# A change to a kernel

A Trainium2 kernel in raw Bass. Each change is traced through the code before it is run; then its result is given, and at the end why.

## The inputs

From the reference program:

~~~python
D_MODEL = 1024
BATCH = 1
SEQ = 256
DEPTH = 1
D_FF = 2816
F_GROUPS = 4
F_GROUP_CH = 128
F_WIDTH = F_GROUPS * F_GROUP_CH
DA_HEADS = 4
DA_HEAD_DIM = 64
DA_V_DIM = 2 * DA_HEAD_DIM
QK_WIDTH = DA_HEADS * 2 * DA_HEAD_DIM
V_WIDTH = DA_HEADS * DA_V_DIM
GATE_WIDTH = 2 * D_MODEL
IN_WIDTH = F_WIDTH + 2 * QK_WIDTH + V_WIDTH + GATE_WIDTH
REL_BUCKETS = 32
REL_MAX_DIST = 128
Q_BLOCK = 128
NORM_EPS = 1e-6
SUBLN_EPS = 1e-5
DEPTH_2 = 2
CHUNK = 64
N_A_LAYERS = DEPTH_2 // 2
N_B_LAYERS = DEPTH_2 - N_A_LAYERS
A_WIDTH = 2 * D_MODEL
A_GROUP_LEN = 128
A_HEAD_CH = 128
A_HEADS = A_WIDTH // A_HEAD_CH
B_HEAD_DIM = 64
B_HEADS = D_MODEL // B_HEAD_DIM
B_WIDTH = B_HEADS * B_HEAD_DIM
B_PREV_CHUNKS = 8
B_BAND = (B_PREV_CHUNKS + 1) * CHUNK
B_LEFT_PAD = B_PREV_CHUNKS * CHUNK
REL_CLIP = 256
N_REL = 2 * REL_CLIP + 1
EPS = 1e-6
NEG_INF = -1e30
_drawn_inputs = setup_inputs
def setup_inputs(seed=0):
    out = dict(first_inputs(seed))
    for name, value in second_inputs(seed + 1).items():
        if name != "x":
            out[name + "_2"] = value
    return out
def setup_inputs(seed=0):
    import zlib
    import numpy as np
    out = dict(_drawn_inputs(seed))
    spreads = {}
    factors = {'ffn1_norm': 4.879,
     'mix_norm': 2.947,
     'lambda_k1': 8.0,
     'lambda_q2': 8.0,
     'subln_g': 7.006,
     'ffn2_norm': 6.946,
     'a_norm_g_2': 3.753,
     'a_ln_g_2': 8.0,
     'a_ln_b_2': 8.0,
     'kv_norm_g_2': 8.0,
     'b_norm_g_2': 8.0,
     'final_norm_g_2': 2.843}
    for name, (base, spread) in spreads.items():
        noise = np.random.default_rng([zlib.crc32(name.encode()), seed]).standard_normal(out[name].shape)
        drawn = base * np.exp(spread * noise) if base else spread * noise
        out[name] = __import__('jax').numpy.asarray(drawn.astype(out[name].dtype))
    for name, factor in factors.items():
        out[name] = (out[name] * factor).astype(out[name].dtype)
    return out
~~~

## The kernel

This version passes the check below. Parts that the changes do not touch are left out, as marked.

~~~python
import itertools
from contextlib import ExitStack
import numpy as np
import concourse.bass as bass
from concourse import mybir
from concourse.alu_op_type import AluOpType as ALU
P = 128
TOK = 256
NT = TOK // P
D = 1024
KD = D // P
BC = 256
FF = 2816
NF = FF // BC
HEADS1, VDIM1, DH = 4, 128, 64
# ... lines 16 to 22 left out
N_FROM = [1, 2, 3, 4, 5, 6, 7, 8, 12, 16, 23, 32, 46, 64, 91]
BUCKETS = list(range(15, -1, -1)) + list(range(17, 32))
STEPS = [1 - n for n in N_FROM[::-1]] + N_FROM
NSTEP = len(STEPS)
# ... lines 27 to 42 left out
BLOCKS += [("chunk", k, i) for k, i in (("v", 0), ("v", 1), ("k", 0), ("q", 0), ("z", 0), ("k", 1), ("q", 1), ("v", 2), ("v", 3),
                                        ("k", 2), ("q", 2), ("z", 1), ("k", 3), ("q", 3), ("z", 2), ("z", 3),
                                        ("bout", 0), ("bout", 1), ("bout", 2), ("bout", 3))]
# ... lines 46 to 51 stand in the diff
    _of_slot[_n % NRAW] += 32 if _b[1] == "yab" else 16
    LANDED.append(_of_slot[_n % NRAW])
H0 = {"ffn1": 0, "gates": 11, "ffn2": 15, "gmlp": 26, "chunk": 34}
# ... lines 55 to 66 left out
RS_COL = {("norm", g, t): (32 + 2 * g + t, 1) for g in (0, 1) for t in range(NT)}
RS_COL |= {("head", 0): (74, 4), ("head", 1): (74, 4)}
RS_COL |= {("norm", 2, t): (36 + t, 1) for t in range(NT)}
RS_COL |= {(what, t): (c + t, 1) for t in range(NT) for what, c in (("first", 104), ("pair", 106))}
# ... lines 71 to 77 stand in the diff
def squares_done(g, t):
# ... lines 79 to 91 stand in the diff
    "pair0": "pairs of blocks multiplied for token tile 0", "pair_silu": "first gate of the second layer, tile 0",
    "pair_h": "and its h",
    "acc_end": "banks of ACC that TensorE has ended (3 a phase; the last one, at the end its last half, counts in used)",
    "end_gain": "halves of the last gain in banks", "end_xg": "last norm: a half row of X times the gain",
    "end_row": "and times the power", "end_q": "quarters of the last half row", "end_var": "all but the last quarter row in its variance",
# ... lines 97 to 134 left out
def build(nc, T, out):
    f32, f32r, i32 = mybir.dt.float32, mybir.dt.float32r, mybir.dt.int32
    ACT, AX = mybir.ActivationFunctionType, mybir.AxisListType
    ctx = ExitStack()
    with ctx:
        KB = 1024
        cursor = [-(-nc.sbuf_base // 64) * 64]
        def at(name, cols, dt, offset):
            return nc.alloc_sbuf_tensor_at(name, [P, cols], dt, offset=offset)
# ... lines 144 to 149 left out
        RAW = [sb(f"raw{s}", KD * BC) for s in range(NRAW)]
        HI_ALL, LO_ALL = sb("hi", NHL * KD * BC, f32r), sb("lo", NHL * KD * BC, f32r)
        HI, LO = ([a[:, s * KD * BC:(s + 1) * KD * BC] for s in range(NHL)] for a in (HI_ALL, LO_ALL))
        X = sb("residual", NT * D)
        XN = sb("xn", NT * D)
        xn1 = cursor[0] - 4 * D
        HH_LAST, HL_LAST = at("h_hi_last", 512, f32r, xn1), at("h_lo_last", 512, f32r, xn1 + 2 * KB)
# ... lines 157 to 163 stand in the diff
        IDENT = sb("ident", P)
        ST = sb("stats", 112)
        HALF = sb("minus_half", 4)
        r0 = region(16 * KB)
        XK_ALL = at("xTk", 2 * KD * TOK, f32r, r0)
# ... lines 169 to 172 left out
        a0 = region(44 * KB)
# ... lines 174 to 179 left out
        PT1 = [at("attnT_a", 512, f32, a0 + 23 * KB), at("attnT_b", 512, f32, a0 + 25 * KB)]
        SUBG = at("subln", VDIM1, f32, a0 + 27 * KB)
        LQ = at("lambda_in", 4 * DH, f32, a0 + 27 * KB + 512)
        REL = at("rel", NT * TOK, f32, a0 + 29 * KB)
        FTS = REL
# ... lines 185 to 194 stand in the diff
        VL = [at(f"v_ln{b}", 512, f32, a0 + 8 * KB + 2 * b * KB) for b in range(2)]
        MX = at("mixed", 512, f32, a0 + 12 * KB)
        BST = at("v_stats", NT * 4 * 6, f32, a0 + 14 * KB)
        WG, WU = at("wide_gate", 512, f32, a0 + 20 * KB), at("wide_up", 512, f32, a0 + 22 * KB)
# ... lines 199 to 201 left out
        HH2 = [at(f"h_hi_c{b}", 512, f32r, a0 + (28 + 2 * b) * KB) for b in range(2)]
        HL2 = [at(f"h_lo_c{b}", 512, f32r, a0 + (32 + 2 * b) * KB) for b in range(2)]
        KT2, QT2 = SB, GAIN[0][:, 0:512]
        G, U, M, R = [ctx.enter_context(nc.psum_tensor(n, [P, 512], f32)) for n in ("pG", "pU", "pM", "pR")]
# ... lines 206 to 211 stand in the diff
            return ap.rearrange("p (a c) -> p a c", a=a)
        def fbc(ap, n):
            return ap.unsqueeze(2).broadcast_to([ap.shape[0], ap.shape[1], n])
# ... lines 215 to 225 left out
                ("chunk", "q"): (w_qz, 0), ("chunk", "z"): (w_qz, 4)}
        ROWS = {("ffn1", "down"): T["ffn1_wd"][0], ("gates", "wout"): T["w_out"][0], ("ffn2", "down"): T["ffn2_wd"][0],
                ("gmlp", "aout"): T["a_w_out_2"][0], ("chunk", "bout"): T["b_w_out_2"][0]}
# ... lines 229 to 238 stand in the diff
                sp.dma_start(dst[:, 4:8, :], cols_of(T["w_attn_out"][0], i)).then_inc(full[s], 16)
            elif (ph, kind) in ROWS:
                dst = RAW[s][:, :].rearrange("p (r c) -> p r c", r=2)
                sp.dma_start(dst, rows_of(ROWS[ph, kind], i)).then_inc(full[s], 16)
            else:
                w, j = COLS[ph, kind]
                sp.dma_start(v3(RAW[s][:, :], KD), cols_of(w, j + i)).then_inc(full[s], 16)
        def load_half(sp, n, half):
            w, j = COLS[BLOCKS[n][:2]]
# ... lines 248 to 278 stand in the diff
            if quarter == 3:
                op.then_inc(S["lo"], 1)
        def lo_half(dve, n, half):
            if half == 0:
                dve.wait_ge(S["hi"], n + 1)
            c = slice(half * KD * BC // 2, (half + 1) * KD * BC // 2)
# ... lines 285 to 295 stand in the diff
            if n > 1:
                sp.wait_ge(S["xn"], rows_done(n - 2, 1))
            sp.dma_start(GAIN[n % 2][:, :], w.partition_broadcast(P)).then_inc(S[f"gain{n % 2}"], 16)
        def to_features(pe, n, bank, x, k0=0, nk=KD, half_way=0, other=None, first_half=None, other_free=None):
            wh, wl = v3(HI[n % NHL][:, :], KD), v3(LO[n % NHL][:, :], KD)
            for f in range(2):
# ... lines 302 to 304 left out
                for k in range(nk):
                    if half_way and f == 0 and k == nk // 2:
                        pe.wait_ge(S["xt_lo"], half_way)
# ... lines 308 to 331 left out
        def to_tokens(pe, n, bank, x, tiles=range(NT), half_way=0, ks=range(KD)):
            wh, wl = v3(HI[n % NHL][:, :], KD), v3(LO[n % NHL][:, :], KD)
            for t in tiles:
                o = bank[:, t * BC:(t + 1) * BC]
                for k in ks:
                    if half_way and k == KD // 2:
                        pe.wait_ge(S["xt_lo"], half_way)
                    xh, xl = (v3(x[c][:, :], KD)[:, k, t * P:(t + 1) * P] for c in range(2))
                    pe.matmul(o, xh, wh[:, k, :], start=(k == 0), stop=False)
                    pe.matmul(o, xh, wl[:, k, :], start=False, stop=False)
                    end = pe.matmul(o, xl, wh[:, k, :], start=False, stop=(k == KD - 1))
            return end
        def pair_to_tokens(pe, n, bank, x, t, half_way=0, ks=range(KD)):
# ... lines 345 to 347 left out
            for k in ks:
                if half_way and k == KD // 2:
                    pe.wait_ge(S["xt_lo"], half_way)
# ... lines 351 to 361 left out
        def contract_part(pe, ph, i, t, halves=(0, 1), rs=range(2)):
# ... lines 363 to 403 left out
        def transposes(pe, q, t):
            g = q if q < 3 else q + 1
            for half in range(2):
# ... lines 407 to 411 left out
                end.then_inc(S["xt_ps"], 1)
        def busy(pe, n):
            for _ in range(n):
                pe.matmul(ACC[2][:, 0:P], IDENT[:, :], IDENT[:, :], start=True, stop=True)
        def first_block(pe, n, bank, t, ks):
            for k in ks:
# ... lines 418 to 461 stand in the diff
            gate, up = ("ffn1", "gate", i), ("ffn1", "up", i)
            if i - 1 in WIDE1:
                free = [summed(("ffn1", "up", i - 1), f) for f in range(2)]
# ... lines 465 to 470 left out
        def pe_ffn(pe, ph, q, after=None):
            for i in range(NF):
# ... lines 473 to 480 left out
                if i == 0:
                    pe.wait_ge(S["silu"], H0[ph])
                    pe.wait_ge(S["xt_lo"], 4 * q + 1)
# ... lines 484 to 486 left out
                    pair_to_tokens(pe, n, G, XT, 0, ks=range(6, KD)).then_inc(S["pair0"], 1)
                    pe.wait_ge(S["xt_lo"], 4 * q + 3)
                    pair_to_tokens(pe, n, U, XT, 1, half_way=4 * q + 4).then_inc(S["used"], 2)
                else:
                    if ph == "ffn1":
                        if i == NF - 1:
                            wide_to_features(pe, (ph, "gate", i), (G, U), [summed((ph, "up", i - 1), f) for f in range(2)])
                        else:
                            pe.wait_ge(S["silu"], H0[ph] + i)
                            to_features(pe, n, G, XT).then_inc(S["used"], 1)
# ... lines 497 to 513 left out
                    if ph == "ffn1" and i == NF - 1:
                        to_features(pe, n + 1, G, XT, other=U, other_free=summed((ph, "gate", i), 1)).then_inc(S["used"], 1)
                    elif ph == "ffn1":
                        to_features(pe, n + 1, U, XT).then_inc(S["used"], 1)
# ... lines 518 to 676 left out
        def one_to_tokens(pe, n, bank, place, t, ks=range(KD)):
# ... lines 678 to 866 left out
        def square(act, g, t, c):
            act.activation(SA[:, :] if (t, c) == (1, 0) else XN[:, half_row(t, c)], X[:, half_row(t, c)], ACT.Square,
                           scale=D ** -0.5,
                           accum_out=ST[:, 4 * g + 2 * t + c:4 * g + 2 * t + c + 1]).then_inc(S["ssq"], 1)
        def variance(dve, g, t):
            dve.wait_ge(S["ssq"], squares_done(g, t))
            c = RS_COL["norm", g, t][0]
            k = 4 * g + 2 * t
            dve.tensor_scalar(ST[:, c:c + 1], ST[:, k:k + 1], ST[:, k + 1:k + 2], 1e-6, ALU.add,
                              ALU.add).then_inc(S["var"], 1)
        def power(pool, what):
            c, w = RS_COL[what]
            pool.wait_ge(S["var"], RS_ORDER.index(what) + 1)
            pool.tensor_tensor(ST[:, c:c + w], ST[:, c:c + w], HALF[:, 0:w], ALU.pow).then_inc(S["rsqrt"], 1)
        def power_first(pool, t):
            pool.wait_ge(S["var"], RS_ORDER.index(("first", t)) + 1)
            pool.tensor_tensor(ST[:, 104 + t:105 + t], ST[:, 38 + 2 * t:39 + 2 * t], HALF[:, 0:1],
                               ALU.pow).then_inc(S["rsqrt"], 1)
        def rows(dve, g, t, dst, rstd_of=None):
# ... lines 886 to 888 left out
            dve.wait_ge(S[f"gain{g % 2}"], 16 * (g // 2 + 1))
# ... lines 890 to 893 left out
        def add_acc(dve, t, c, scale):
            dve.scalar_tensor_tensor(out=X[:, half_row(t, c)], in0=ACC[2 * t + c][:, :], scalar=scale,
                                     in1=X[:, half_row(t, c)], op0=ALU.mult, op1=ALU.add).then_inc(S["res"], 1)
        def xt_dst(x, b):
            t, half = b // 2, b % 2
            return v3(x[:, :], KD)[:, 4 * half:4 * half + 4, t * P:(t + 1) * P]
        def xt_hi(act, q, x, b):
            act.wait_ge(S["xt_ps"], 4 * q + b + 1)
            act.activation(xt_dst(x[0], b), v3(xt_bank(q, b)[:, :], 4), ACT.Copy).then_inc(S["xt_hi"], 1)
        def xt_lo(dve, q, x, b):
            dve.wait_ge(S["xt_hi"], 4 * q + b + 1)
            dve.tensor_tensor(xt_dst(x[1], b), v3(xt_bank(q, b)[:, :], 4), xt_dst(x[0], b).bitcast(f32),
                              ALU.subtract).then_inc(S["xt_lo"], 1)
# ... lines 907 to 915 stand in the diff
            dve.wait_ge(S["rb"], b // 2 + 1)
            dve.wait_ge(S[f"xf{b}"], 1)
            dve.tensor_tensor(normed(b), xf(b), RB[b // 2].unsqueeze(1).broadcast_to([P, 4, P]), ALU.mult).then_inc(S["xn"], 1)
        def xt_hi_first(act, b):
            act.wait_ge(S["xn"], b + 1)
            act.activation(xt_dst(XT[0], b), normed(b), ACT.Copy).then_inc(S["xt_hi"], 1)
        def xt_lo_first(dve, b):
            dve.wait_ge(S["xt_hi"], b + 1)
            dve.tensor_tensor(xt_dst(XT[1], b), normed(b), xt_dst(XT[0], b).bitcast(f32), ALU.subtract).then_inc(S["xt_lo"], 1)
        def h_hi(act, ph, i):
# ... lines 926 to 930 left out
            if ph in ("ffn1", "ffn2") and i == 0:
                act.wait_ge(S["hT"], 1 if ph == "ffn1" else 2)
                act.activation(HH[:, :], M[:, :], ACT.Copy).then_inc(S["hh"], 1)
# ... lines 934 to 937 left out
            act.activation(h_parts(ph, i)[0][:, :], H[:, :], ACT.Copy).then_inc(S["hh"], 1)
        LAST = D + 512
        def act_end(act):
            act.wait_ge(S["gain1"], 16 * 4)
            for c, bank in enumerate((G, U)):
                act.activation(bank[:, :], GAIN[1][:, c * 512:(c + 1) * 512], ACT.Copy).then_inc(S["end_gain"], 1)
# ... lines 944 to 946 left out
            for n, k in enumerate((31, 108)):
                act.wait_ge(S["res"], 19 + n + 1)
                cols = slice(LAST + n * BC, LAST + (n + 1) * BC)
                act.activation(XN[:, cols], X[:, cols], ACT.Square, scale=D ** -0.5,
                               accum_out=ST[:, k:k + 1]).then_inc(S["ssq"], 1)
            k = RS_COL["norm", 7, 1][0]
            act.wait_ge(S["rsqrt"], RS_ORDER.index(("norm", 7, 1)) + 1)
            act.wait_ge(S["end_xg"], 1)
            o = XN[:, half_row(1, 0)]
            act.activation(o, o, ACT.Copy, scale=ST[:, k:k + 1]).then_inc(S["end_row"], 1)
# ... lines 957 to 1068 left out
        def t1_act(act, n):
            act.wait_ge(S["m_t1_ps"], n)
            for bank, dst, sem in ((M, SA, "m_t1a"), (R, SB, "m_t1b")):
                half = bank[:, 0:4 * NCH].rearrange("p (g c k) -> p g c k", g=2, c=2)
                full = dst[:, :].rearrange("p (g c k) -> p g c k", g=2, c=2)
# ... lines 1074 to 1198 left out
        def warm(act, func):
            n = next(warmings)
            if n:
                act.wait_ge(S["warm"], n)
            act.activation(ST[:, 111:112], HALF[:, 0:1], func).then_inc(S["warm"], 1)
# ... lines 1204 to 1295 left out
        def act_chunk(act):
# ... lines 1297 to 1331 left out
            def p_t(i):
                if i:
                    act.wait_ge(S["b_pv"], i)
                for bank in PT_ORDER[i]:
                    if bank is not R:
                        two = slice(2, 4) if bank is U else slice(0, 2)
                        act.wait_ge(S["b_pT_ps"], pt_count(i, bank))
                        act.activation(v3(PTB[:, :], 4)[:, two, P:3 * P], v3(bank[:, :], 2),
                                       ACT.Copy).then_inc(S["b_pTa"], 1)
# ... lines 1341 to 1398 left out
        def h_lo(dve, ph, i):
            dve.wait_ge(S["hh"], H0[ph] + i + 1)
            a, b = h_parts(ph, i)
# ... lines 1402 to 1407 stand in the diff
                add_acc(dve, 0, c, scale)
            lo_half(dve, n + 1, 1)
            variance(dve, g, 0)
            rows(dve, g, 0, XN)
# ... lines 1412 to 1425 left out
        def dve_end(dve):
# ... lines 1427 to 1431 left out
            dve.wait_ge(S["rsqrt"], RS_ORDER.index(("norm", 7, 0)) + 1)
            for c in range(2):
                dve.wait_ge(S["end_gain"], c + 1)
                dve.scalar_tensor_tensor(out=XN[:, half_row(0, c)], in0=(G, U)[c][:, :], scalar=ST[:, k:k + 1],
                                         in1=X[:, half_row(0, c)], op0=ALU.mult, op1=ALU.mult).then_inc(S["xn"], 1)
# ... lines 1437 to 1443 left out
            dve.scalar_tensor_tensor(out=o, in0=R[:, 0:BC], scalar=1.0, in1=o, op0=ALU.mult, op1=ALU.add).then_inc(S["res"], 1)
            dve.wait_ge(S["ssq"], squares_done(7, 1))
            dve.tensor_scalar(ST[:, 109:110], ST[:, 30:31], ST[:, 31:32], 1e-6, ALU.add, ALU.add).then_inc(S["end_var"], 1)
            dve.wait_ge(S["end_var"], 1)
            dve.wait_ge(S["ssq"], squares_done(7, 1) + 1)
            k = RS_COL["norm", 7, 1][0]
            dve.tensor_scalar(ST[:, k:k + 1], ST[:, 109:110], ST[:, 108:109], None, ALU.add).then_inc(S["var"], 1)
            dve.wait_ge(S["rsqrt"], RS_ORDER.index(("norm", 7, 1)) + 1)
            dve.wait_ge(S["end_gain"], 2)
            for q in range(2):
                cols = slice(LAST + q * BC, LAST + (q + 1) * BC)
# ... lines 1455 to 1463 stand in the diff
                              ALU.arith_shift_right).then_inc(S["bias_rel"], 1)
            dve.tensor_scalar(POS[:, q0 + 4:q0 + 6], POS[:, q0:q0 + 2], 4095, None,
                              ALU.bitwise_and).then_inc(S["bias_rel"], 1)
            dve.wait_ge(S["bias_rel"], 4)
            dve.tensor_copy(ST[:, 96:100], POS[:, q0 + 2:q0 + 6]).then_inc(S["bias_rel"], 1)
# ... lines 1469 to 1473 left out
            for t in range(NT):
                dve.scalar_tensor_tensor(out=REL[:, t * TOK:(t + 1) * TOK], in0=kl, scalar=ST[:, 98 + t:99 + t],
                                         in1=BTMP[:, t * TOK:(t + 1) * TOK], op0=ALU.subtract,
                                         op1=ALU.add).then_inc(S["bias_rel"], 1)
# ... lines 1478 to 1481 left out
            dve.tensor_tensor(v3(rises[:, 0:n * h4], n), v3(low[:, 0:n * h4], n)[:, ::-1, :],
                              v3(low[:, h4:], n)[:, ::-1, :], ALU.subtract).then_inc(S["bias_rel"], 1)
            dve.tensor_tensor(rises[:, n * h4:(n + 1) * h4], RBI[:, 17 * h4:18 * h4], RBI[:, 0:h4],
                              ALU.subtract).then_inc(S["bias_rel"], 1)
            dve.tensor_tensor(rises[:, (n + 1) * h4:NSTEP * h4], RBI[:, 18 * h4:32 * h4], RBI[:, 17 * h4:31 * h4],
                              ALU.subtract).then_inc(S["bias_rel"], 1)
            first, final = BUCKETS[0] * h4, BUCKETS[-1] * h4
            dve.tensor_tensor(BASE[:, :], RBI[:, first:first + h4], RBI[:, final:final + h4],
                              ALU.add).then_inc(S["bias_rel"], 1)
# ... lines 1491 to 1502 left out
        def bias_sign(act, s):
# ... lines 1504 to 1508 left out
            act.activation(SGN[s % 4][:, :], REL[:, :], ACT.Sign,
                           bias=STAB[:, 4 * NSTEP + s:4 * NSTEP + s + 1]).then_inc(S["bias_sign"], 1)
# ... lines 1511 to 1515 left out
            else:
                if s > 2:
                    act.wait_ge(S["bias_acc"], s - 2)
                act.activation(PROD[s % 2], SGN[s % 4][:, :], ACT.Copy, scale=rise).then_inc(S["bias_prod"], 1)
        def bias_out(act):
            act.wait_ge(S["bias_dve"], 3 * NSTEP)
            for h, bank in enumerate((M, R)):
                act.activation(B1_OF[:, :, h, :], v3(bank[:, :], NT), ACT.Copy).then_inc(S["bias_out"], 1)
# ... lines 1524 to 1566 left out
        def dve_ffn2(dve):
            def h_last(up):
                first, second = slice(0, TOK), slice(TOK, 512)
# ... lines 1570 to 1582 left out
            for i in range(1, NF):
# ... lines 1584 to 1600 left out
                dve.tensor_tensor(H[:, :], WU[:, :], SA[:, :], ALU.mult).then_inc(S["h"], 1)
# ... lines 1602 to 1604 left out
        def wide_iteration_dve(dve, i):
# ... lines 1606 to 1618 left out
            dve.tensor_tensor(H[:, :], SB[:, :], SA[:, :], ALU.mult).then_inc(S["h"], 1)
# ... lines 1620 to 1623 left out
        def dve_ffn(dve, ph):
            for i in range(NF if ph == "ffn1" else 1):
# ... lines 1626 to 1645 left out
                if (ph, i) == ("ffn2", 0):
                    dve.wait_ge(S["pair_silu"], 1)
                    dve.tensor_tensor(H[:, 0:BC], G[:, BC:512], SA[:, 0:BC], ALU.mult).then_inc(S["pair_h"], 1)
                    dve.wait_ge(S["silu"], H0[ph] + 1)
                    dve.tensor_tensor(H[:, BC:512], U[:, BC:512], SA[:, BC:512], ALU.mult).then_inc(S["h"], 1)
                else:
                    dve.wait_ge(S["used"], n + 2)
                    dve.wait_ge(S["silu"], H0[ph] + i + 1)
                    if i == NF - 1:
                        dve.tensor_tensor(H[:, 0:TOK], G[:, 0:TOK], SA[:, 0:TOK], ALU.mult).then_inc(S["h_half"], 1)
                        dve.tensor_tensor(H[:, TOK:512], U[:, TOK:512], SA[:, TOK:512], ALU.mult).then_inc(S["h"], 1)
                        dve.wait_ge(S["h_half"], 1)
                    elif i:
                        dve.tensor_tensor(H[:, :], U[:, :], SA[:, :], ALU.mult).then_inc(S["h"], 1)
                    else:
                        k = RS_COL["norm", 0, 0][0]
# ... lines 1662 to 1668 stand in the diff
                    lo(dve, n + 1 + LEAD)
                if bias and i == 0:
                    bias_prepare(dve)
# ... lines 1672 to 1676 left out
        def m_softmax_dve(dve, j):
# ... lines 1678 to 1681 left out
            else:
                dve.wait_ge(S["bias_dve"], 3 * NSTEP)
                dve.wait_ge(S["bias_acc"], NSTEP - 1)
            for h in range(2):
                sc = v3(XN[:, h * D:(h + 1) * D], 4)
                for st in range(2):
                    dve.wait_ge(S["m_s"], 4 * j + 2 * h + st + 1)
                    dve.tensor_tensor(sc[:, st::2, :], v3(ACC[2 * h + st][:, :], NT), B1_OF[:, :, 2 * j + h, :],
                                      ALU.add).then_inc(S["m_add"], 1)
                dve.wait_ge(S["m_add"], 4 * j + 2 * h + 2)
                mx = ST[:, 80 + 4 * h:84 + 4 * h]
                dve.tensor_reduce(mx, sc, AX.X, ALU.max).then_inc(S["m_max"], 1)
                dve.wait_ge(S["m_max"], 2 * j + h + 1)
                dve.tensor_scalar(mx, mx, -1.0, None, ALU.mult).then_inc(S["m_neg"], 1)
        def m_attn_dve(dve, j):
# ... lines 1697 to 1703 left out
            for b in range(4):
# ... lines 1705 to 1708 left out
                dve.scalar_tensor_tensor(out=e1, in0=e1, scalar=ST[:, 88 + 2 * b:89 + 2 * b], in1=e2, op0=ALU.mult,
                                         op1=ALU.add).then_inc(S["m_attn"], 1)
        def ft_add_dve(dve, j):
# ... lines 1712 to 1714 left out
            for o, s, sign in ((y[:, :, 1:128], sin, 1.0), (y[:, :, NCOS:TOK], sin_back, -1.0)):
                dve.scalar_tensor_tensor(out=o, in0=s, scalar=sign, in1=o, op0=ALU.mult, op1=ALU.add).then_inc(S["m_ft"], 1)
        def ft_lo_dve(dve, j):
            sl = slice(2 * j * TOK, 2 * (j + 1) * TOK)
            dve.wait_ge(S["m_ft_hi"], j + 1)
            dve.tensor_tensor(FT[1][:, sl], FTS[:, :], FT[0][:, sl].bitcast(f32), ALU.subtract).then_inc(S["m_ft_lo"], 1)
        def onorm_dve(dve, j):
# ... lines 1722 to 1724 left out
            dve.tensor_copy(H[:, :], PVB[j][:, :]).then_inc(S["m_on"], 1)
            dve.wait_ge(S["m_on"], j + 1)
            dve.tensor_tensor(OSQ[:, :], H[:, :], H[:, :], ALU.mult).then_inc(S["m_sq"], 1)
# ... lines 1728 to 1731 left out
            dve.tensor_scalar(r, r, 1.0 / VDIM1, 1e-5, ALU.mult, ALU.add).then_inc(S["var"], 1)
# ... lines 1733 to 1775 left out
        def dve_gates(dve):
# ... lines 1777 to 1788 left out
            def gated_last():
                first, second = slice(0, TOK), slice(TOK, 512)
# ... lines 1791 to 1856 left out
                dve.tensor_scalar(v1, x0, x1, 1e-6, ALU.add, ALU.add).then_inc(S["var"], 1)
# ... lines 1858 to 1969 left out
            dve.tensor_scalar(ST[:, 72:74], mv[:, :, 1], 1e-6, None, ALU.add).then_inc(S["var"], 1)
# ... lines 1971 to 2017 left out
        def b_softmax(dve, i):
# ... lines 2019 to 2021 left out
            for n, bank in enumerate((G, U)):
                dve.wait_ge(S["b_s"], 4 * i + 2 + n)
                dve.tensor_tensor(v3(XN[:, 0:D], 4)[:, n::2, ::-1], v3(bank[:, :], 2)[:, :, ::-1], hb[:, n::2, :],
                                  ALU.add).then_inc(S["b_add"], 1)
            dve.wait_ge(S["b_add"], 3 * i + 2)
            dve.tensor_reduce(ST[:, 80:84], v3(XN[:, 0:D], 4), AX.X, ALU.max).then_inc(S["b_max"], 1)
# ... lines 2028 to 2030 left out
            dve.tensor_tensor(v3(XN[:, D:1536], 4)[:, :, ::-1], v3(R[:, :], 4)[:, :, ::-1], hb[:, :, 0:P],
                              ALU.add).then_inc(S["b_add"], 1)
            dve.wait_ge(S["b_add"], 3 * i + 3)
            dve.tensor_reduce(ST[:, 84:88], v3(XN[:, D:1536], 4), AX.X, ALU.max).then_inc(S["b_max"], 1)
            dve.wait_ge(S["b_max"], 2 * i + 2)
            dve.tensor_scalar(ST[:, 84:88], ST[:, 84:88], -1.0, None, ALU.mult).then_inc(S["b_neg"], 1)
        def b_probs(dve, i):
# ... lines 2038 to 2040 left out
            for o, c, w in ((XN[:, 0:D], 88, TOK), (XN[:, D:1536], 92, P)):
                dve.tensor_tensor(v3(o, 4), v3(o, 4), fbc(ST[:, c:c + 4], w), ALU.mult).then_inc(S["b_p"], 1)
# ... lines 2043 to 2047 left out
        def b_h(dve, i):
            dve.wait_ge(S["b_pv"], i + 1)
            dve.wait_ge(S["b_sz"], i + 1)
            dve.wait_ge(S["hl"], H0["chunk"] + i)
            dve.tensor_tensor(H[:, :], M[:, :], SA[:, :], ALU.mult).then_inc(S["h"], 1)
        def dve_chunk(dve):
            n = NTH["chunk", "v", 0]
            dve_turn(dve, 3, 5, 4, "gmlp", 1.0, XK, n)
            for t in range(NT):
                dve.wait_ge(S["xt_ps"], 16 + 2 * t + 2)
                rows(dve, 6, t, XN, rstd_of=5)
            lo(dve, n + 3)
            for b in range(4):
                xt_lo(dve, 5, XT, b)
            lo(dve, n + 4)
            dve.wait_ge(S["b_hb"], 16)
# ... lines 2064 to 2121 left out
        def pool_bias(pool):
            for s in range(1, NSTEP):
# ... lines 2124 to 2127 left out
                pool.tensor_tensor(B1_OF[:, :, 3, :], B1_OF[:, :, 3, :], v3(PROD[s % 2], NT), ALU.add).then_inc(S["bias_acc"], 1)
        def load_ln_params(pool, i):
            pool.dma_start(APAR[i % 2][:, :], T["a_par"][i, :].partition_broadcast(P)).then_inc(S[f"a_par{i % 2}"], 16)
        def load_w_s(pool):
            pool.wait_ge(S["lo"], NTH["ffn2", "gate", 2] + 1)
            pool.dma_start(WT[:, :], T["a_ws_t"]).then_inc(S["a_ws"], 16)
# ... lines 2134 to 2136 left out
        def store(engine, t, c):
            rows_out = out[0].rearrange("(t p) (n c) -> t n p c", p=P, n=2)
            engine.dma_start(rows_out[t, c], XN[:, half_row(t, c)]).then_inc(S["out_done"], 16)
        def store_quarter(engine, q):
            rows_out = out[0].rearrange("(t p) (n c) -> t n p c", p=P, n=4)
            engine.dma_start(rows_out[1, 2 + q], XN[:, LAST + q * BC:LAST + (q + 1) * BC]).then_inc(S["out_done"], 16)
# ... lines 2143 to 2168 stand in the diff
                    sp.dma_start(SUBG[:, :], T["subln_g"][0].partition_broadcast(P)).then_inc(S["const_in"], 16)
                    sp.dma_start(CC[:, :], T["dft_ch"]).then_inc(S["const_in"], 16)
                    sp.dma_start(v3(CS[:, :], NT), T["dft_tok"]).then_inc(S["const_in"], 16)
                elif b == ("gates", "ga", 0):
# ... lines 2173 to 2188 left out
                store_quarter(sp, q)
            sp.wait_ge(S["out_done"], 5 * 16)
        @block.gpsimd
# ... lines 2192 to 2201 stand in the diff
            for what in RS_ORDER[2:RS_ORDER.index(("first", 0))]:
                power(pool, what)
            load_w_s(pool)
# ... lines 2205 to 2219 left out
            power(pool, ("norm", 7, 0))
            pool.wait_ge(S["res"], 16 + 3)
            pool.wait_ge(S["gain1"], 16 * 4)
            pool.tensor_tensor(XN[:, half_row(1, 0)], X[:, half_row(1, 0)], GAIN[1][:, 0:512], ALU.mult).then_inc(S["end_xg"], 1)
# ... lines 2224 to 2242 stand in the diff
            act_ffn(act, "ffn1")
            act_turn(act, 0, 1, 1, XT, NTH["mixin", "v", 0])
            act_mixin(act)
# ... lines 2246 to 2250 left out
            act_gmlp(act)
            act_turn(act, 3, 5, 4, XK, NTH["chunk", "v", 0])
            act_chunk(act)
# ... lines 2254 to 2276 stand in the diff
            dve_ffn(dve, "ffn1")
            dve_mixin(dve)
            dve_gates(dve)
# ... lines 2280 to 2282 left out
            dve_gmlp(dve)
            dve_chunk(dve)
            dve_end(dve)
# ... lines 2286 to 2291 stand in the diff
            pe_ffn(pe, "ffn2", 2, 3)
            pe_gmlp(pe)
            pe_chunk(pe)
def kernel(**inputs):
    import concourse.bacc as bacc
    from concourse.bass_utils import run_bass_kernel_spmd
    arrays = {name: np.ascontiguousarray(a) for name, a in inputs.items()}
    ch, tk = np.arange(P), np.arange(TOK)
    ang_c = 2 * np.pi * (np.outer(ch, ch) % P) / P
    ang_t = 2 * np.pi * (np.outer(tk, tk) % TOK) / TOK
    cos, sin = np.cos(ang_c)[:, :NCH], np.sin(ang_c)[:, :NCH]
# ... lines 2303 to 2309 stand in the diff
    nc = bacc.Bacc("TRN2", target_bir_lowering=False, num_devices=1)
    T = {name: nc.dram_tensor("in_" + name, a.shape, mybir.dt.from_np(a.dtype), kind="ExternalInput").ap()
         for name, a in arrays.items()}
    out = nc.dram_tensor("out", (1, TOK, D), mybir.dt.float32, kind="ExternalOutput").ap()
# ... lines 2314 to 2316 left out
~~~

## The check

Each version is built for the chip and then run in the instruction-level simulator with its race detector on. The run must end, and the outputs must be finite and agree with the reference within bounds. A version can fail by a data race, a semaphore race, a deadlock, NaN or inf, wrong values, a read of memory that it has not written, or a refusal by the build. The simulator fills memory that was never written with NaN and refuses most reads of bytes that still belong to an earlier tile. The race detector takes semaphore waits and drains, with what follows from them, as order. Queue order serves between TensorE's matmuls and transposes, except in the row-tile case below; on another engine it does not order a compute instruction's write after an earlier compute instruction's read, whatever the distance. It also counts as data races, when nothing orders them, two engines on one PSUM bank and 32-partition quadrant, reads included; two matmuls from different row tiles of one tiling mode into one bank and quadrant; and two Pool instructions in which different Q7 cores both read or both write the same 16 partitions, the cores being counted from each operand's start partition. A wait on an engine's compute instruction covers its earlier compute instructions. Most reads of SBUF or PSUM bytes last written under another tensor's name are refused, padding included.

## Change 1, to the kernel above

~~~diff
--- before.py
+++ after.py
@@ -46,6 +46,7 @@
 NTH = {b: n for n, b in enumerate(BLOCKS)}
 NB = len(BLOCKS)
 NRAW, NHL = 4, 4
+UNSPLIT = 2
 LEAD = 3
 LANDED, _of_slot = [], [0] * NRAW
 for _n, _b in enumerate(BLOCKS):
@@ -71,7 +72,7 @@
 RS_COL |= {("ln",): (72, 2)}
 RS_COL |= {("norm", g, t): (32 + 2 * g + t, 1) for g in (5, 7) for t in range(NT)}
 RS_ORDER = list(RS_COL)
-GAINS = ["ffn1_norm", "mix_norm", "ffn2_norm", "final_norm", "a_norm_g_2", "kv_norm_g_2", "b_norm_g_2",
+GAINS = [None, "mix_norm", "ffn2_norm", "final_norm", "a_norm_g_2", "kv_norm_g_2", "b_norm_g_2",
          "final_norm_g_2"]
 def rows_done(g, t, half=1):
     return 2 * UNITS.index((g, t)) + half + 1
@@ -79,13 +80,14 @@
     return 2 * [u for u in UNITS if u[0] != 6].index((g, t)) + 2
 SEMS = {
     "hi": "hi parts of weight blocks", "lo": "lo parts of weight blocks", "used": "weight blocks multiplied",
-    "x_in00": "x of token tile 0 loaded, its first half", "x_in01": "its second half",
-    "x_in10": "x of token tile 1 loaded, its first half", "x_in11": "its second half",
+    "x_in0": "x^T of token tile 0 loaded, its first half", "x_in1": "its second half",
+    "x_in2": "x^T of token tile 1 loaded, its first half", "x_in3": "its second half",
+    "x_sq": "halves of it squared", "x_sum": "squares of a token tile summed over the chunks of features",
+    "x_var": "and over the features of a chunk", "x_rows": "x loaded", "mean": "1 / D",
     "first0": "first half of weight block 0 loaded", "first1": "first half of weight block 1 loaded",
     "xf0": "x^T of token tile 0 times the first gain, first half", "xf1": "its second half",
     "xf2": "that of token tile 1, first half", "xf3": "its second half",
-    "gc_ps": "first gain by features in a bank", "gc": "and in SBUF", "rb": "powers of the first norm along columns",
-    "hi_first": "hi part of the first half of block 1",
+    "rb": "powers of the first norm along columns",
     "const_in": "lambda vectors, subln gain and DFT matrices loaded",
     "gain0": "norm gains loaded into GAIN[0]", "gain1": "norm gains loaded into GAIN[1]",
     "ident": "identity (2 steps)", "half": "the exponent -1/2",
@@ -157,7 +159,7 @@
         XT_ALL = sb("xT", 2 * KD * TOK, f32r)
         XT = [XT_ALL[:, c * KD * TOK:(c + 1) * KD * TOK] for c in range(2)]
         GAIN = [sb("gain0", D), sb("gain1", D)]
-        G8, GC = GAIN[0][0:KD, 0:P], GAIN[0][:, 512:512 + KD]
+        GC = GAIN[0][:, 512:512 + KD]
         SA, SB, H = sb("stage_a", 512), sb("stage_b", 512), sb("h", 512)
         HH, HL = sb("h_hi", 512, f32r), sb("h_lo", 512, f32r)
         OSQ = at("o_squared", 512, f32, cursor[0] - 2 * KB)
@@ -185,10 +187,11 @@
         BTMP = at("bias_step", 2 * 512, f32, a0 + 31 * KB)
         PROD = [BTMP[:, b * 512:(b + 1) * 512] for b in range(2)]
         XTF, XTN = at("xT_first", NT * D, f32, r0 + 8 * KB), at("xT_normed", NT * D, f32, r0)
+        XRAW, XSQ, SSQ, MEAN = XN, X, SB, ST[:, 110:111]
         SGN = [at(f"bias_sign{b}", 512, f32, r0 + b * 2 * KB) for b in range(4)]
         BASE = at("bias_base", HEADS1, f32, a0 + 43 * KB + 512)
-        STAB = at("step_table", NSTEP * 5, f32, a0 + 39 * KB)
-        RBI = at("rel_bias", 32 * HEADS1, f32, a0 + 39 * KB + 704)
+        TABLES = at("bias_tables", 5 * NSTEP + 32 * HEADS1, f32, a0 + 39 * KB)
+        STAB, RBI = TABLES[:, 0:5 * NSTEP], TABLES[:, 5 * NSTEP:]
         POS = at("positions", 3 * TOK + 8, i32, a0 + 40 * KB + 256)
         APAR = [at(f"ln_slices{b}", 3 * BC, f32, a0 + 3 * b * KB) for b in range(2)]
         WT = at("wsT", HEADS2 * P, f32, a0 + 24 * KB)
@@ -206,6 +209,7 @@
         ACC = [ctx.enter_context(nc.psum_tensor(f"pAcc{i}", [P, 512], f32)) for i in range(4)]
         XBANK, XBANK_M, XBANK_B = (G, U, M, R), (G, U, R, ACC[0]), (ACC[2], ACC[3], R, ACC[0])
         RB = (ACC[0][:, 0:P], ACC[3][:, 0:P])
+        VAR = (ACC[1][:, 0:1], ACC[2][:, 0:1])
         S = {n: ctx.enter_context(nc.semaphore("s_" + n)) for n in SEMS}
         full = [ctx.enter_context(nc.semaphore(f"s_full{s}")) for s in range(NRAW)]
         def v3(ap, a):
@@ -229,10 +233,10 @@
         def load_block(sp, n):
             ph, kind, i = BLOCKS[n]
             s = n % NRAW
-            if n >= NRAW:
+            if n in (NRAW, NRAW + 1):
+                sp.wait_ge(S["used"], n - NRAW + 1)
+            elif n > NRAW:
                 sp.wait_ge(S["lo"], n - NRAW + 1)
-            if n in (NRAW, NRAW + 1):
-                sp.wait_ge(S["used"], 1)
             if kind == "yab":
                 dst = v3(RAW[s][:, :], KD)
                 sp.dma_start(dst[:, 0:4, :], cols_of(T["w_fourier_out"][0], i)).then_inc(full[s], 16)
@@ -248,31 +252,17 @@
             rows = slice(4 * half, 4 * half + 4)
             sp.dma_start(v3(RAW[n][:, :], KD)[:, rows, :], cols_of(w, j + BLOCKS[n][2])[:, rows, :]).then_inc(
                 full[n] if half else S[f"first{n}"], 16)
-        def hi_half(act, half):
-            act.wait_ge(*((full[1], LANDED[1]) if half else (S["first1"], 16)))
-            c = slice(half * KD * BC // 2, (half + 1) * KD * BC // 2)
-            op = act.activation(HI[1][:, c], RAW[1][:, c], ACT.Copy)
-            if half:
-                op.then_inc(S["hi"], 2)
-            else:
-                op.then_inc(S["hi_first"], 1)
-        def lo_of_half(dve, half):
-            dve.wait_ge(*((S["hi"], 2) if half else (S["hi_first"], 1)))
-            c = slice(half * KD * BC // 2, (half + 1) * KD * BC // 2)
-            op = dve.tensor_tensor(LO[1][:, c], RAW[1][:, c], HI[1][:, c].bitcast(f32), ALU.subtract)
-            if half:
-                op.then_inc(S["lo"], 2)
         def hi(act, n):
             if n < NB:
                 act.wait_ge(full[n % NRAW], LANDED[n])
                 if n >= NHL:
                     act.wait_ge(S["used"], n - NHL + 1)
-                act.activation(HI[n % NHL][:, :], RAW[n % NRAW][:, :], ACT.Copy).then_inc(S["hi"], 1)
+                act.activation(HI[n % NHL][:, :], RAW[n % NRAW][:, :], ACT.Copy).then_inc(S["hi"], UNSPLIT + 1 if n == UNSPLIT else 1)
         def lo(dve, n):
             if n < NB:
                 dve.wait_ge(S["hi"], n + 1)
                 dve.tensor_tensor(LO[n % NHL][:, :], RAW[n % NRAW][:, :], HI[n % NHL][:, :].bitcast(f32),
-                                  ALU.subtract).then_inc(S["lo"], 1)
+                                  ALU.subtract).then_inc(S["lo"], UNSPLIT + 1 if n == UNSPLIT else 1)
         def lo_quarter(dve, n, quarter):
             c = slice(quarter * KD * BC // 4, (quarter + 1) * KD * BC // 4)
             op = dve.tensor_tensor(LO[n % NHL][:, c], RAW[n % NRAW][:, c], HI[n % NHL][:, c].bitcast(f32), ALU.subtract)
@@ -285,11 +275,11 @@
             op = dve.tensor_tensor(LO[n % NHL][:, c], RAW[n % NRAW][:, c], HI[n % NHL][:, c].bitcast(f32), ALU.subtract)
             if half:
                 op.then_inc(S["lo"], 1)
-        def load_x(engine, t, c):
-            engine.dma_start(X[:, t * D + c * 512:t * D + (c + 1) * 512],
-                             T["x"][0, t * P:(t + 1) * P, c * 512:(c + 1) * 512]).then_inc(S[f"x_in{t}{c}"], 16)
-        def load_gain_first(engine):
-            engine.dma_start(G8, T[GAINS[0]][0].rearrange("(k p) -> k p", p=P)).then_inc(S["gain0"], 16)
+        def load_x_t(engine, b):
+            engine.dma_start(XRAW[:, b * 512:(b + 1) * 512], T["x_t"][:, b * 512:(b + 1) * 512]).then_inc(S[f"x_in{b}"], 16)
+        def load_x(sp):
+            sp.wait_ge(S["x_sum"], 2)
+            sp.dma_start(v3(X[:, :], NT), T["x"][0].rearrange("(t p) c -> p t c", p=P)).then_inc(S["x_rows"], 16)
         def load_gain(sp, n):
             w = T[GAINS[n]]
             w = w if len(w.shape) == 1 else w[0]
@@ -418,44 +408,34 @@
                 end = pe.matmul(bank[:, t * BC:(t + 1) * BC], XTF[:, t * D + k * P:t * D + (k + 1) * P],
                                 v3(RAW[n][:, :], KD)[:, k, :], start=(k == 0), stop=(k == KD - 1))
             return end
-        def x_transposes(pe, t, half):
-            b = 2 * t + half
-            pe.wait_ge(S[f"x_in{t}{half}"], 16)
-            for k in range(4):
-                c = t * D + (4 * half + k) * P
-                end = pe.transpose(XBANK[b][:, k * P:(k + 1) * P], X[:, c:c + P], IDENT[:, :])
-            end.then_inc(S["xt_ps"], 1)
         def power_row(pe, t):
             c = RS_COL["norm", 0, t][0]
             pe.wait_ge(S["rsqrt"], RS_ORDER.index(("norm", 0, t)) + 1)
             pe.transpose(RB[t], ST[:, c:c + 1].broadcast_to([P, P]), IDENT[:, :]).then_inc(S["rb"], 1)
+        def mean_square(pe, t):
+            pe.wait_ge(S["x_sum"], t + 1)
+            pe.matmul(VAR[t], SSQ[:, t * P:(t + 1) * P], MEAN, start=True, stop=True).then_inc(S["x_var"], 1)
         def pe_start(pe):
-            busy(pe, 7)
-            x_transposes(pe, 0, 0)
-            pe.wait_ge(S["gain0"], 16)
-            pe.transpose(ACC[1][:, 0:KD], G8, IDENT[0:KD, 0:KD]).then_inc(S["gc_ps"], 1)
-            x_transposes(pe, 0, 1)
+            busy(pe, 10)
             pe.wait_ge(S["xf0"], 1)
             pe.wait_ge(S["first0"], 16)
             first_block(pe, 0, G, 0, range(0, 4))
+            mean_square(pe, 0)
             pe.wait_ge(S["xf1"], 1)
             pe.wait_ge(full[0], LANDED[0])
-            first_block(pe, 0, G, 0, range(4, 6))
+            first_block(pe, 0, G, 0, range(4, KD))
             power_row(pe, 0)
-            first_block(pe, 0, G, 0, range(6, KD))
-            x_transposes(pe, 1, 0)
-            x_transposes(pe, 1, 1)
+            pe.wait_ge(S["xf2"], 1)
+            first_block(pe, 0, G, 1, range(0, 4))
+            pe.wait_ge(S["xf3"], 1)
+            first_block(pe, 0, G, 1, range(4, KD)).then_inc(S["used"], 1)
+            mean_square(pe, 1)
             pe.wait_ge(S["first1"], 16)
             first_block(pe, 1, U, 0, range(0, 4))
             power_row(pe, 1)
             pe.wait_ge(full[1], LANDED[1])
             first_block(pe, 1, U, 0, range(4, KD))
-            pe.wait_ge(S["xf2"], 1)
-            pe.wait_ge(S["xf3"], 1)
-            first_block(pe, 0, G, 1, range(0, KD)).then_inc(S["used"], 1)
-            pe.wait_ge(S["lo"], 2)
-            pe.wait_ge(S["xt_lo"], 3)
-            to_tokens(pe, 1, U, XT, (1,), half_way=4).then_inc(S["used"], 1)
+            first_block(pe, 1, U, 1, range(0, KD)).then_inc(S["used"], 1)
         def up_banks(i):
             return (ACC[3], R) if i == 1 else (M, R)
         def wide_iteration(pe, i):
@@ -907,9 +887,21 @@
         def xf(b):
             return v3(XTF[:, b * 512:(b + 1) * 512], 4)
         def xt_first(dve, b):
-            dve.wait_ge(S["xt_ps"], b + 1)
-            dve.tensor_tensor(xf(b), v3(XBANK[b][:, :], 4), fbc(GC[:, 4 * (b % 2):4 * (b % 2) + 4], P),
+            dve.wait_ge(S["gain0"], 16)
+            dve.wait_ge(S[f"x_in{b}"], 16)
+            dve.tensor_tensor(xf(b), v3(XRAW[:, b * 512:(b + 1) * 512], 4), fbc(GC[:, 4 * (b % 2):4 * (b % 2) + 4], P),
                               ALU.mult).then_inc(S[f"xf{b}"], 1)
+        def square_first(act, b):
+            act.wait_ge(S[f"x_in{b}"], 16)
+            act.activation(XSQ[:, b * 512:(b + 1) * 512], XRAW[:, b * 512:(b + 1) * 512], ACT.Square).then_inc(S["x_sq"], 1)
+        def sum_first(dve, t):
+            dve.wait_ge(S["x_sq"], 2 * t + 2)
+            dve.tensor_reduce(SSQ[:, t * P:(t + 1) * P], XSQ[:, t * D:(t + 1) * D].rearrange("p (k c) -> p c k", k=KD),
+                              AX.X, ALU.add).then_inc(S["x_sum"], 1)
+        def variance_first(dve, t):
+            dve.wait_ge(S["x_var"], t + 1)
+            c = RS_COL["norm", 0, t][0]
+            dve.tensor_scalar(ST[:, c:c + 1], VAR[t], 1e-6, None, ALU.add).then_inc(S["var"], 1)
         def normed(b):
             return v3(XTN[:, b * 512:(b + 1) * 512], 4)
         def norm_first(dve, b):
@@ -1402,6 +1394,8 @@
             src = M if ph in ("ffn1", "ffn2") and i == 0 else H
             dve.tensor_tensor(b[:, :], src[:, :], a[:, :].bitcast(f32), ALU.subtract).then_inc(S["hl"], 1)
         def dve_turn(dve, r, g, q, ph, scale, x, n):
+            if r == 0:
+                dve.wait_ge(S["x_rows"], 16)
             lo_half(dve, n + 1, 0)
             for c in range(2):
                 dve.wait_ge(S["acc_end"], 3 * r + c + 1)
@@ -1455,9 +1449,9 @@
                 dve.scalar_tensor_tensor(out=XN[:, cols], in0=U[:, q * BC:(q + 1) * BC], scalar=ST[:, k:k + 1],
                                          in1=X[:, cols], op0=ALU.mult, op1=ALU.mult).then_inc(S["end_q"], 1)
         def bias_prepare(dve):
-            dve.wait_ge(S["bias_pos"], 64)
-            kh, kl = POS[:, TOK:2 * TOK], POS[:, 2 * TOK:3 * TOK]
-            q0 = 3 * TOK
+            dve.wait_ge(S["bias_pos"], 32)
+            kh, kl = POS[:, TOK + 8:2 * TOK + 8], POS[:, 2 * TOK + 8:3 * TOK + 8]
+            q0 = TOK
             dve.tensor_scalar(kh, POS[:, 0:TOK], 12, None, ALU.arith_shift_right).then_inc(S["bias_rel"], 1)
             dve.tensor_scalar(kl, POS[:, 0:TOK], 4095, None, ALU.bitwise_and).then_inc(S["bias_rel"], 1)
             dve.tensor_scalar(POS[:, q0 + 2:q0 + 4], POS[:, q0:q0 + 2], 12, None,
@@ -1662,7 +1656,9 @@
                         dve.wait_ge(S["silu_first"], 1)
                         dve.scalar_tensor_tensor(out=H[:, 0:BC], in0=U[:, 0:BC], scalar=ST[:, k:k + 1], in1=SA[:, 0:BC],
                                                  op0=ALU.mult, op1=ALU.mult).then_inc(S["h_first"], 1)
-                        dve.tensor_tensor(H[:, BC:512], U[:, BC:512], SA[:, BC:512], ALU.mult).then_inc(S["h"], 1)
+                        k = RS_COL["norm", 0, 1][0]
+                        dve.scalar_tensor_tensor(out=H[:, BC:512], in0=U[:, BC:512], scalar=ST[:, k:k + 1], in1=SA[:, BC:512],
+                                                 op0=ALU.mult, op1=ALU.mult).then_inc(S["h"], 1)
                 if i == NF - 1:
                     h_lo(dve, ph, i)
                 if i < NF - 1:
@@ -2143,26 +2139,22 @@
         block = ctx.enter_context(nc.Block())
         @block.sync
         def _(sp):
-            load_x(sp, 0, 0)
+            load_x_t(sp, 0)
             load_half(sp, 0, 0)
             load_half(sp, 0, 1)
-            load_x(sp, 1, 0)
-            load_x(sp, 1, 1)
+            load_x_t(sp, 2)
+            load_x_t(sp, 3)
             load_half(sp, 1, 0)
             load_half(sp, 1, 1)
             load_block(sp, 2)
-            sp.dma_start(POS[:, 0:TOK], T["positions"][0].partition_broadcast(P),
-                         allow_slow_non_contiguous=True).then_inc(S["bias_pos"], 16)
-            sp.dma_start(POS[:, 3 * TOK:3 * TOK + NT], T["positions"][0].rearrange("(t p) -> p t", p=P),
-                         allow_slow_non_contiguous=True).then_inc(S["bias_pos"], 16)
-            sp.dma_start(RBI[:, :], T["rel_bias"].rearrange("b h -> (b h)").partition_broadcast(P),
-                         allow_slow_non_contiguous=True).then_inc(S["bias_pos"], 16)
-            sp.dma_start(STAB[:, 4 * NSTEP:5 * NSTEP], T["steps"].partition_broadcast(P),
-                         allow_slow_non_contiguous=True).then_inc(S["bias_pos"], 16)
             load_block(sp, 3)
+            sp.dma_start(POS[:, 0:TOK + NT], T["bias_positions"]).then_inc(S["bias_pos"], 16)
+            sp.dma_start(TABLES[:, 4 * NSTEP:], T["bias_tables"]).then_inc(S["bias_pos"], 16)
             for n in range(LEAD + 1, NB):
                 b = BLOCKS[n - LEAD]
-                if b == ("ffn1", "gate", 3):
+                if b == ("ffn1", "gate", 2):
+                    load_x(sp)
+                elif b == ("ffn1", "gate", 3):
                     load_gain(sp, 1)
                     for m, name in enumerate(("lambda_q1", "lambda_k1", "lambda_q2", "lambda_k2")):
                         sp.dma_start(LQ[:, m * DH:(m + 1) * DH], T[name][0].partition_broadcast(P)).then_inc(S["const_in"], 16)
@@ -2192,10 +2184,12 @@
         def _(pool):
             pool.memset(IDENT[:, :], 0.0).then_inc(S["ident"], 1)
             pool.memset(HALF[:, :], -0.5).then_inc(S["half"], 1)
+            pool.memset(MEAN, 1.0 / D).then_inc(S["mean"], 1)
             pool.wait_ge(S["ident"], 1)
             pool.affine_select(out=IDENT[:, :], in_=IDENT[:, :], compare_op=ALU.not_equal, fill=1.0, base=0,
                                pattern=[[-1, P]], channel_multiplier=1).then_inc(S["ident"], 1)
             pool.wait_ge(S["half"], 1)
+            pool.wait_ge(S["mean"], 1)
             power(pool, ("norm", 0, 0))
             power(pool, ("norm", 0, 1))
             pool_bias(pool)
@@ -2224,19 +2218,15 @@
             power(pool, ("norm", 7, 1))
         @block.scalar
         def _(act):
-            load_x(act, 0, 1)
-            load_gain_first(act)
+            load_x_t(act, 1)
+            act.dma_start(GC, T["gain_first"]).then_inc(S["gain0"], 16)
             act.wait_ge(S["half"], 1)
             warm(act, ACT.Square)
-            for t in range(NT):
-                for c in range(2):
-                    act.wait_ge(S[f"x_in{t}{c}"], 16)
-                    square(act, 0, t, c)
+            for b in range(4):
+                square_first(act, b)
+            warm(act, ACT.Silu)
             xt_hi_first(act, 0)
             xt_hi_first(act, 1)
-            hi_half(act, 0)
-            hi_half(act, 1)
-            warm(act, ACT.Silu)
             xt_hi_first(act, 2)
             xt_hi_first(act, 3)
             hi(act, 2)
@@ -2254,23 +2244,20 @@
             act_end(act)
         @block.vector
         def _(dve):
-            dve.wait_ge(S["gc_ps"], 1)
-            dve.tensor_copy(GC, ACC[1][:, 0:KD]).then_inc(S["gc"], 1)
-            dve.wait_ge(S["gc"], 1)
             xt_first(dve, 0)
             xt_first(dve, 1)
-            variance(dve, 0, 0)
+            sum_first(dve, 0)
+            variance_first(dve, 0)
+            xt_first(dve, 2)
+            xt_first(dve, 3)
+            sum_first(dve, 1)
             norm_first(dve, 0)
             norm_first(dve, 1)
-            variance(dve, 0, 1)
-            xt_first(dve, 2)
-            xt_first(dve, 3)
+            variance_first(dve, 1)
             xt_lo_first(dve, 0)
             xt_lo_first(dve, 1)
             norm_first(dve, 2)
             norm_first(dve, 3)
-            lo_of_half(dve, 0)
-            lo_of_half(dve, 1)
             xt_lo_first(dve, 2)
             xt_lo_first(dve, 3)
             lo(dve, 2)
@@ -2286,6 +2273,7 @@
         @block.tensor
         def _(pe):
             pe.wait_ge(S["ident"], 2)
+            pe.wait_ge(S["mean"], 1)
             pe_ffn(pe, "ffn1", 0, 1)
             pe_mixin(pe)
             pe_gates(pe)
@@ -2303,7 +2291,12 @@
     arrays["dft_ch"] = (np.concatenate([cos, sin], 1) / np.sqrt(P * TOK)).astype(np.float32)
     dft = np.concatenate([np.cos(ang_t)[:, :NCOS], -np.sin(ang_t)[:, 1:NSIN + 1]], 1).reshape(NT, P, TOK)
     arrays["dft_tok"] = np.ascontiguousarray(dft.transpose(1, 0, 2)).astype(np.float32)
-    arrays["steps"] = 0.5 - np.array(STEPS, np.float32)
+    arrays["x_t"] = np.ascontiguousarray(arrays["x"][0].reshape(NT, P, KD, P).transpose(3, 0, 2, 1)).reshape(P, NT * D)
+    arrays["gain_first"] = np.ascontiguousarray(arrays.pop("ffn1_norm")[0].reshape(KD, P).T)
+    positions = arrays.pop("positions")[0]
+    arrays["bias_positions"] = np.concatenate([np.tile(positions, (P, 1)), positions.reshape(NT, P).T], axis=1)
+    tables = np.concatenate([0.5 - np.array(STEPS, np.float32), arrays.pop("rel_bias").reshape(-1)])
+    arrays["bias_tables"] = np.tile(tables, (P, 1))
     parts = [arrays.pop(name).reshape(AW // BC, BC) for name in ("a_ln_g_2", "a_ln_b_2", "a_b_s_2")]
     arrays["a_par"] = np.concatenate(parts, axis=1)
     arrays["a_ws_t"] = np.ascontiguousarray(arrays.pop("a_w_s_2")[0].transpose(2, 0, 1)).reshape(P, HEADS2 * P)
~~~

### Trace

1. Hunks, in order.
- `UNSPLIT = 2`; `GAINS[0] = None`. `SEMS` gains `x_in0..3`, `x_sq`, `x_sum`, `x_var`, `x_rows`, `mean`, and loses `x_in00`, `x_in01`, `x_in10`, `x_in11`, `gc_ps`, `gc`, `hi_first`. The returns of `rows_done` and `squares_done` are context lines.
- `G8` is dropped. `XRAW, XSQ, SSQ, MEAN = XN, X, SB, ST[:, 110:111]`. `TABLES` replaces two tensors. `VAR` lies in ACC[1] and ACC[2].
- `load_block` waits for blocks 4 and 5; block 1 loses its hi/lo split; `hi` and `lo` add 3 at n = 2.
- `load_x_t`; `load_x` after `x_sum`; `load_gain_first` removed.
- `x_transposes` removed, `mean_square` added, `pe_start` reordered.
- `xt_first`, `square_first`, `sum_first`, `variance_first`.
- `dve_turn` waits `x_rows`; POS offsets move; H tile 1 is scaled.
- Queue bodies for SP, Pool, ACT, DVE and PE; host arrays.

2. Do the host layouts match? `x_t` goes from (t, token, k, feature) to (feature, t, k, token), so its column is t*1024 + k*128 + token, which `first_block` reads. `gain_first` is [128, 8] with feature k*128 + p. POS takes 258 columns: positions at 0..255, token positions at 256..257, their parts up to 261, kh at 264..519, kl at 520..775, inside 776. TABLES has 5*30 + 128 = 278 columns; columns 120..277 are 158, and the host row has 30 + 128 = 158. Its 1112 bytes end before POS, which starts 1280 bytes after the table. All of this agrees.

3. Are the weight counts right? `hi` and `lo` jump to 3 at block 2, and `lo(dve, 2)` waits hi >= 3. Block 4 overwrites RAW[0] after used >= 1, block 5 overwrites RAW[1] after used >= 2, and block 6 waits lo >= 3. PE increments `used` after both tiles of block 0, then of block 1. Each RAW overwrite has its guard.

4. Is XT still complete when block 2 is multiplied, now that the `xt_lo` waits are gone from `pe_start`? The DVE order puts all four `xt_lo_first` before `lo(dve, 2)`, so a wait on lo >= 3 would cover them. The lines with the wait for block 2 are left out. No fault is shown.

5. Mean square: SSQ is [128 features, 128 tokens], written by `tensor_reduce` after `x_sq` reaches 2 or 4. The matmul with MEAN gives [128, 1], the mean per token. MEAN is set by Pool and PE waits `mean` >= 1. In G, tile 0 ends (k 4..7) before tile 1 starts; U does the same, so no start flag clears an open sum. `VAR[1]` shares ACC[2] with `busy`, all on PE; DVE reads it after `x_var` >= 2, and `power_row(1)` follows var and rsqrt. The PSUM page of the Trainium skill asks for guarding by bank and quadrant; these chains do that.

6. X: ACT writes squares into X, DVE reads them, and SP waits `x_sum` >= 2 before loading x. `dve_turn` with r == 0 waits `x_rows` >= 16 before `add_acc`. XN is written by DMA under its own name and read after each `x_in`. The gain's 16 on `gain0` replaces the former 16, so `rows` at g = 2 still needs 32. H tile 1 takes power column ("norm", 0, 1), ordered through `rb` >= 2. These close.

7. Which counts did the removed blocks feed? The old ACT loop called `square(act, 0, t, c)` four times, each with `.then_inc(S["ssq"], 1)`. The new `square_first` increments `x_sq` only. The reader is
`dve.wait_ge(S["ssq"], squares_done(g, t))`,
with `return 2 * [u for u in UNITS if u[0] != 6].index((g, t)) + 2` unchanged. The old code called `variance(dve, 0, 0)`, so (0, 0) is in UNITS, or `index` would have raised an error; likewise (0, 1). Nothing takes them out now. The list itself is left out, but with these two units first the values are 2, 4, then 6 for (1, 0) and 8 for (1, 1).

8. Run the first turn. `dve_turn` adds both halves of tile 0, does `lo_half`, then calls `variance(dve, 1, 0)`, which waits ssq >= 6. Residual tile 0 can produce two squares, so ssq is 2. The squares of tile 1 need tile 1's residual adds, which the printed start of `dve_turn` places after this variance. Before the change ssq was 4 + 2 = 6 here. Could a later ACT square fill the gap? Even the last printed waits, `squares_done(7, 1)` and the same plus 1, count the four from norm 0, so the total is four short in any case. No new line adds to `ssq`.

9. The removed `x_transposes` had a similar role: four calls, each `end.then_inc(S["xt_ps"], 1)`. `xt_hi` still waits `xt_ps` at 4*q + b + 1; for q = 1, b = 0 that is 5. The first transposes of q = 1 now raise it only to 1, and all four only to 4. So ACT would stand at 5, and the transposes of q = 2 depend on work behind that wait. `dve_chunk` also still waits 16 + 2t + 2. This is a second shortage of four, reached after the first.

10. Does `xn` have the same shortage? `norm_first` still increments it four times, and `xt_hi` and `xt_lo` still get four each from the first norm. `var` gets its first two from `variance_first`. Those counts stay whole.

11. Weighing: layouts, bank use and overwrites close, apart from left-out lines. The lost `ssq` increments stop DVE in the first turn on every schedule, and the lost `xt_ps` increments would stop ACT next. Neither wait can be met by an unrelated instruction. The forecast is a hang at the turn from ffn1 to the mixer, before any output is stored.

Verdict before the run: it deadlocks (chance of passing: 4 in 100).

### Result

The version deadlocked.

~~~text
DeadlockException: Deadlock detected!
simulate(): machine quiescent with 46 timeline(s) still parked — deadlock:
  core 0 I-1067: parked on SemWait { wait: SyncWait { sync_type: semaphore, id: 138, ant_name: Some("s_xt_ps"), wait_mode: sem_ge_imm, wait_value: Some(5), wait_reg: None }, receive_overhead_ns: 8 }
  core 0 I-214: parked on SemWait { wait: SyncWait { sync_type: semaphore, id: 101, ant_name: Some("s_lo"), wait_mode: sem_ge_imm, wait_value: Some(36), wait_reg: None }, receive_overhead_ns: 0 }
  core 0 I-2547: parked on SemWait { wait: SyncWait { sync_type: semaphore, id: 134, ant_name: Some("s_ssq"), wait_mode: sem_ge_imm, wait_value: Some(6), wait_reg: None }, receive_overhead_ns: 7 }
  core 0 I-4851: parked on SemWait { wait: SyncWait { sync_type: semaphore, id: 137, ant_name: Some("s_xn"), wait_mode: sem_ge_imm, wait_value: Some(5), wait_reg: None }, receive_overhead_ns: 29 }
[cut]
~~~

## Trying a fix

Steps 7 to 9 found this. `s_ssq` parked at 6 is their `variance(dve, 1, 0)`; `s_xt_ps` parked at 5 is their `xt_hi` for q = 1, b = 0. `s_xn` at 5 and `s_lo` at 36 likely follow. Both lost fours must return, so that left-out waits keep their counts.

~~~diff
--- before.py
+++ after.py
@@ -83,5 +83,5 @@
     "x_in0": "x^T of token tile 0 loaded, its first half", "x_in1": "its second half",
     "x_in2": "x^T of token tile 1 loaded, its first half", "x_in3": "its second half",
-    "x_sq": "halves of it squared", "x_sum": "squares of a token tile summed over the chunks of features",
+    "x_sum": "squares of a token tile summed over the chunks of features",
     "x_var": "and over the features of a chunk", "x_rows": "x loaded", "mean": "1 / D",
     "first0": "first half of weight block 0 loaded", "first1": "first half of weight block 1 loaded",
@@ -435,5 +435,5 @@
             power_row(pe, 1)
             pe.wait_ge(full[1], LANDED[1])
-            first_block(pe, 1, U, 0, range(4, KD))
+            first_block(pe, 1, U, 0, range(4, KD)).then_inc(S["xt_ps"], 4)
             first_block(pe, 1, U, 1, range(0, KD)).then_inc(S["used"], 1)
         def up_banks(i):
@@ -894,7 +894,7 @@
         def square_first(act, b):
             act.wait_ge(S[f"x_in{b}"], 16)
-            act.activation(XSQ[:, b * 512:(b + 1) * 512], XRAW[:, b * 512:(b + 1) * 512], ACT.Square).then_inc(S["x_sq"], 1)
+            act.activation(XSQ[:, b * 512:(b + 1) * 512], XRAW[:, b * 512:(b + 1) * 512], ACT.Square).then_inc(S["ssq"], 1)
         def sum_first(dve, t):
-            dve.wait_ge(S["x_sq"], 2 * t + 2)
+            dve.wait_ge(S["ssq"], squares_done(0, t))
             dve.tensor_reduce(SSQ[:, t * P:(t + 1) * P], XSQ[:, t * D:(t + 1) * D].rearrange("p (k c) -> p c k", k=KD),
                               AX.X, ALU.add).then_inc(S["x_sum"], 1)
~~~

The four squares of `square_first` now count in `ssq`, so the first turn can reach 6. One matmul of `pe_start` adds 4 to `xt_ps`, ahead of the first `transposes` in the same queue, so `xt_hi` can reach 5. Every later count is as before the change. The risk is a fault behind the hang, such as a reuse of column 110 or of `SB` in left-out lines, or an order that the old `xt_ps` waits gave. Chance of passing: 82 in 100.

The patched version passed the check.

The run confirms that restoring four `ssq` and four `xt_ps` increments ends the hang; it did not test either alone, and nothing ran on a chip. The patch cures the fault and gives up nothing of the change. "Both lost fours must return" is too strong: every later wait on `ssq` and `xt_ps`, those in left-out lines included, could ask for four less. As patched, a matmul supplies four `xt_ps` counts that name no transpose.

## Why change 1 failed

A semaphore wait above every reachable count never ends; the rule comes from the code and the message. Before the change, four `square` calls and four transposing steps of `x_transposes` kept the absolute counts whole; change 1 removed both and kept the waits. A chip would hang too (not run); the Trainium skill's page on debugging hangs lists unsatisfiable semaphore waits as a cause.

The trace in hindsight. The forecast was right. Steps 7 and 8 decided it, and step 9 found the `xt_ps` shortage as well; these steps hold. The message shows waits on both semaphores in one stop, but only its `ssq` wait bears out a shortage. With DVE parked before `rows` of the first turn, the transposes of that turn have no input, so `xt_hi` would stand at 5 even with four earlier `xt_ps` increments. The `xt_ps` shortage therefore rests on the code, and step 9's order, the second shortage reached after the first, is not contradicted. The wait for `xn` at 5 agrees with step 10. Step 7 took the order of `UNITS` as an assumption, and the printed 6 settles it. Step 8 relied on the left-out rest of `dve_turn` for the squares of tile 1. Step 4 left its covering wait unseen; the patched version's pass settles that doubt for the checker.

To carry over. When a change removes or adds increments of a semaphore, recount every later absolute wait on it, including index formulas such as `squares_done` and `4 * q + b + 1`.
